# A change to a kernel

A Trainium2 kernel in raw Bass. Each change is traced through the code before it is run; then its result is given, and at the end why.

## The inputs

From the reference program:

~~~python
D_MODEL = 1024
BATCH = 1
SEQ = 256
DEPTH = 2
CHUNK = 64
Q_BLOCK = 128
N_A_LAYERS = DEPTH // 2
N_B_LAYERS = DEPTH - N_A_LAYERS
EPS = 1e-6
NEG = -1e30
A_HEADS = 16
A_HEAD_DIM = D_MODEL // A_HEADS
IDX_HEADS = 8
IDX_DIM = 64
TOPK_MAX = 256
A_IN_COLS = A_HEADS * A_HEAD_DIM + 2 * A_HEAD_DIM + IDX_HEADS * IDX_DIM + IDX_DIM + IDX_HEADS
N_BUCKETS = 32
MAX_DISTANCE = 128
B_HEADS = 16
QK_NOPE = 64
QK_ROPE = 32
QK_DIM = QK_NOPE + QK_ROPE
V_DIM = 64
KV_LORA = 256
Q_LORA = 384
ROPE_THETA = 10000.0
D_FF = 4 * D_MODEL
DEPTH_2 = 1
MLSTM_HEADS = 4
MLSTM_HEAD_DIM = D_MODEL // MLSTM_HEADS
MLSTM_WIDTH = MLSTM_HEADS * MLSTM_HEAD_DIM
MLSTM_CONV = 4
MLSTM_CHUNK = 128
ATTN_GROUPS = ((128, 1), (512, 4), (2048, 16))
ATTN_HEADS_PER_GROUP = 8
ATTN_HEAD_DIM = 64
ATTN_N_GROUPS = len(ATTN_GROUPS)
ATTN_HEADS = ATTN_N_GROUPS * ATTN_HEADS_PER_GROUP
ATTN_WIDTH = ATTN_HEADS * ATTN_HEAD_DIM
ATTN_OUT = ATTN_HEADS_PER_GROUP * ATTN_HEAD_DIM
ATTN_BLOCK = 128
def setup_inputs(seed=0):
    out = dict(first_inputs(seed))
    for name, value in second_inputs(seed + 1).items():
        if name != "x":
            out[name + "_2"] = value
    return out
def setup_inputs(seed=0):
    import zlib
    import numpy as np
    out = dict(_drawn_inputs(seed))
    spreads = {}
    factors = {'a_q_norm': 8.0,
     'a_k_norm': 8.0,
     'kv_norm': 8.0,
     'kv_lora_norm': 8.0,
     'k_norm': 8.0,
     'b_attn_norm': 8.0,
     'b_q_lora_norm': 8.0,
     'b_q_norm': 8.0,
     'norm_mix_g_2': 8.0,
     'conv_b_2': 200.0,
     'mlstm_norm_g_2': 47.006,
     'norm_ffn_g_2': 6.544,
     'rel_bias_2': 2.9,
     'norm_final_g_2': 20.171}
    for name, (base, spread) in spreads.items():
        noise = np.random.default_rng([zlib.crc32(name.encode()), seed]).standard_normal(out[name].shape)
        drawn = base * np.exp(spread * noise) if base else spread * noise
        out[name] = __import__('jax').numpy.asarray(drawn.astype(out[name].dtype))
    for name, factor in factors.items():
        out[name] = (out[name] * factor).astype(out[name].dtype)
    return out
~~~

## The kernel

This version passes the check below. Parts that the changes do not touch are left out, as marked.

~~~python
from contextlib import ExitStack
import math
import numpy as np
import concourse.bass as bass
from concourse import mybir
F32 = mybir.dt.float32
F32R = mybir.dt.float32r
BF16 = mybir.dt.bfloat16
ALU = mybir.AluOpType
ACT = mybir.ActivationFunctionType
AX = mybir.AxisListType.X
P = 128
# ... lines 13 to 41 left out
N_RAW, N_SPLIT = 2, 3
SLOT = 2048
# ... lines 44 to 81 left out
def program(nc, t):
# ... lines 83 to 87 left out
    with ctx:
        raw = [sb(f"raw{i}", [P, SLOT]) for i in range(N_RAW)]
        whi = [sb(f"whi{i}", [P, SLOT], F32R) for i in range(N_SPLIT)]
        wlo = [sb(f"wlo{i}", [P, SLOT], F32R) for i in range(N_SPLIT)]
# ... lines 92 to 110 left out
        down_raw = sb("down_raw", [P, 3072])
# ... lines 112 to 115 left out
        tab_a = nc.dram_tensor("tab_a", (16, 512), F32, kind="Internal")
        tab_c = nc.dram_tensor("tab_c", (24, 512), F32, kind="Internal")
        skew_a = nc.dram_tensor("skew_a", (16, P, SEQ), F32, kind="Internal")
        skew_c = nc.dram_tensor("skew_c", (24, P, SEQ), F32, kind="Internal")
# ... lines 120 to 154 left out
        for j in range(2):
            for half in range(2):
                add(f"q{j}{'ab'[half]}", [(0, 4, 512, 0, 512, w_in[:, 4 * half:4 * half + 4, A_Q + 512 * j:A_Q + 512 * j + 512])],
                    SLOT, "dve" if j == half == 0 else "pool")
        for j in range(4):
            rows(f"wo{j}", kview(t["a_w_o"][0]), 2 * j, 2, D)
        up = [kview(t["mlp_w_up"][i]) for i in range(2)]
        down = [kview(t["mlp_w_down"][i]) for i in range(2)]
        first_of = {}
        def mlp_chunks(i):
# ... lines 165 to 170 left out
            for x, (kind, j) in enumerate(seq):
                lo = "pool" if x < 2 else "dve"
                if kind == "u":
# ... lines 174 to 192 left out
        def halves_of(name, j, c0):
            for half in range(2):
                add(f"{name}{j}{'ab'[half]}", [(0, 4, 512, 0, 512, w_in2[:, 4 * half:4 * half + 4, c0 + 512 * j:c0 + 512 * j + 512])],
                    SLOT, "pool" if (name, j) == ("vm", 0) else "dve")
# ... lines 197 to 218 left out
        wg, wu, wd = kview(t["w_gate_2"][0]), kview(t["w_up_2"][0]), kview(t["w_down_2"][0])
        first_of["ffn"] = len(chunks)
# ... lines 221 to 225 left out
        for x, (kind, j) in enumerate(seq):
            lo = "pool" if x < 2 else "dve"
            if kind == "d":
                rows(f"ffn.d{j}", wd, 2 * j, 2, D, down=(2, j))
            else:
                cols(f"ffn.{kind}{j}", wg if kind == "g" else wu, STEP * j, STEP, lo=lo)
        NC = len(chunks)
        index = {c["name"]: n for n, c in enumerate(chunks)}
        raw_sem = [sem(f"weights_landed{i}") for i in range(N_RAW)] + [sem(f"down_weights_landed{i}") for i in range(2)]
        hi_sem = sem("weight_high_ready")
        lo_sem = {"pool": sem("weight_low_ready_pool"), "dve": sem("weight_low_ready_dve")}
        landed, count = [0] * NC, [0] * (N_RAW + 2)
        low, low_n = [0] * NC, {"pool": 0, "dve": 0}
        high, raw_of, split_of = [0] * NC, [0] * NC, [None] * NC
# ... lines 240 to 242 left out
        for c in range(NC):
            chunk = chunks[c]
            if chunk["down"]:
                raw_of[c] = N_RAW + chunk["down"][1] % 2
            else:
                raw_of[c] = n_ring % N_RAW
# ... lines 249 to 251 left out
                if name == "ffn.g0":
                    turn_of = at_split + 1
                if name.startswith("ffn."):
# ... lines 255 to 263 left out
            prev_raw[c] = last_raw.get(raw_of[c])
            last_raw[raw_of[c]] = c
            count[raw_of[c]] += 16 * len(chunk["loads"])
            landed[c] = count[raw_of[c]]
# ... lines 268 to 304 left out
        plan("first_weights_high_ready", ["A.first"])
# ... lines 306 to 389 left out
        down_sum = sem("down_weight_sums_step")
        down_high_raw, down_high_sum = sem("down_weight_high_ready"), sem("down_sum_high_ready")
        down_low_raw, down_low_sum = sem("down_weight_low_ready"), sem("down_sum_low_ready")
        seven_done = sem("down_seven_read")
        def down_chunk(s, p):
            return index[f"ffn.d{p}"]
        def whole_count(s, p):
            return sum(n for t_, n in down_steps.items() if t_ < s) + p + 1
        def sums_count(s, p):
            return sum(n - 1 for t_, n in down_steps.items() if t_ < s) + p + 1
# ... lines 400 to 431 left out
        down_hi = [down_split[:, 7168 * j:7168 * j + 3584] for j in range(2)]
        down_lo = [down_split[:, 7168 * j + 3584:7168 * j + 7168] for j in range(2)]
        wsum = area(14336, 4, 512)
        raw_bufs = [raw[0][:, :], raw[1][:, :], down_raw[:, 0:SLOT], area(16384, SLOT)]
        hidden = down_raw[:, SLOT:SLOT + 1024]
# ... lines 437 to 497 left out
        def _(pe):
# ... lines 499 to 515 left out
            def feature_major(name, x, b, n=256, kt=KT, ready=None, between=None):
                c = index[name]
# ... lines 518 to 534 left out
            def token_major(name, x, b, n=256, kt=KT, ready=None):
                c = index[name]
# ... lines 537 to 564 left out
            def residual_step(tag, j, x, ready, quarters=(0, 1, 2, 3)):
                names = [f"{tag}.res{i}" for i in range(4)]
                c = index[f"{tag}{j}"]
# ... lines 568 to 637 left out
            def seven_products(s, p, order, loop=None, start=False, closing=None, part=None):
                def count(at):
                    return along([at(x) for x in loop[0]], loop[1]) if loop else at(p)
                if part in (None, 0):
                    pe.wait_ge(down_low_raw, count(lambda x: whole_count(s, x)))
                    pe.wait_ge(down_low_sum, count(lambda x: sums_count(s, x)))
                    pe.wait_ge(hidden_low, count(lambda x: whole_count(s, x)))
                wh, wl = [w[p % 2].rearrange("p (a n) -> p a n", n=512) for w in (down_hi, down_lo)]
# ... lines 646 to 653 left out
            def four_products(s, n):
# ... lines 655 to 657 left out
                wh, wl = [w[p % 2][:, 0:2 * D].rearrange("p (k n) -> p k n", n=D) for w in (down_hi, down_lo)]
# ... lines 659 to 794 left out
            c = index["kvwi"]
            hi, lo = slot(c, KT, 200)
            pe.wait_ge(*done["A.first"])
# ... lines 798 to 849 left out
            def queries(j, banks, before_last=None):
                outs = [open_bank(f"q{j}.{blk}", b) for blk, b in enumerate(banks)]
                for part in range(2):
                    c = index[f"q{j}{'ab'[part]}"]
# ... lines 854 to 916 left out
            for part in range(2):
                c = index[f"dq{'ab'[part]}"]
# ... lines 919 to 935 left out
            for part in range(2):
                c = index[f"dkv{'ab'[part]}"]
# ... lines 938 to 961 left out
            def queries_b(j, banks, between=None):
                c = index[f"uq{j}"]
# ... lines 964 to 974 left out
            def keys_values(g, banks):
                c = index[f"ukv{g}"]
# ... lines 977 to 1049 left out
            def token_part(name, part, banks, ready=None):
# ... lines 1051 to 1053 left out
                c = index[f"{name}{'ab'[part]}"]
# ... lines 1055 to 1093 left out
            c = index["if"]
# ... lines 1095 to 1225 left out
            c0 = first_of["ffn"]
            for b in (4, 6):
                pe.wait_ge(read_sem[b], uses[b])
            def wide_step(name, b, lo_count, free, ready=None):
                c = index[f"ffn.{name}"]
# ... lines 1231 to 1242 left out
            for p in range(NF):
                for w in range(2):
                    chunk_done[index[f"ffn.{'gu'[w]}{p}"]] = (gu_full, 2 * p + w + 1)
# ... lines 1246 to 1252 left out
            wide_step("g1", 5, low[index["ffn.g1"]], None)
            wide_step("u1", 7, low[index["ffn.u1"]], None)
# ... lines 1255 to 1261 left out
            def ffn_turn(p, loop=None, closing=None, cut_at=3):
                def count(at):
                    return along([at(x) for x in loop[0]], loop[1]) if loop else at(p)
                wide_step(f"g{p + 1}", 0, count(lambda x: low[index[f"ffn.g{x + 1}"]]), (hidden_step, count(free_up)))
                seven_products(2, p, SEVEN[:cut_at], loop, False, closing, 0)
                wide_step(f"u{p + 1}", 0, count(lambda x: low[index[f"ffn.u{x + 1}"]]),
                          (gate_scaled, count(lambda x: x + 2)))
                seven_products(2, p, SEVEN[cut_at:], loop, False, closing, 1)
            ffn_turn(1)
            with pe.Fori(0, 3) as r:
                for q in range(2):
                    ps_ = [2 + 2 * y + q for y in range(3)]
                    ffn_turn(ps_[0], (ps_, r))
            ffn_turn(8)
            ffn_turn(9, None, "F", 2)
            four_products(2, "F")
        @block.sync
        def _(sp):
            for b in range(NB):
                sp.dma_start(hres[:, b, :], t["x"][0, b * P:b * P + P, :]).then_inc(s_x[b], 16)
            def load(c):
                for off, k, n, col, w, src in chunks[c]["loads"]:
                    dst = raw_bufs[raw_of[c]][:, off:off + k * n].rearrange("p (k n) -> p k n", n=n)
                    sp.dma_start(dst[:, :, col:col + w], src).then_inc(raw_sem[raw_of[c]], 16)
            def freed(cs, r=None):
                users = [prev_raw[c] for c in cs]
                if chunks[users[0]]["down"]:
                    semaphore, values = down_low_raw, [whole_count(*chunks[x]["down"]) for x in users]
                else:
                    semaphore, values = lo_sem[chunks[users[0]]["lo"]], [low[x] for x in users]
                sp.wait_ge(semaphore, values[0] if r is None else along(values, r))
            started = set()
            def static(c):
                if c in started:
                    return
                started.add(c)
                if chunks[c]["down"] == (2, 0):
                    sp.wait_ge(*full["pb1.1"])
                if chunks[c]["down"] == (2, 1):
                    sp.wait_ge(*done["C.m3.lo"])
                if prev_raw[c] is not None:
                    freed([c])
                load(c)
            def ring(cs, view, row0, is_down, r):
                c = cs[0]
                freed(cs, r)
                j0 = row0[0]
                dj = row0[1] - row0[0]
                dst = raw_bufs[raw_of[c]]
                if is_down:
                    src = view[:, bass.ds(r * (2 * dj) + 2 * j0, 2), :]
                    dst = dst.rearrange("p (k n) -> p k n", n=D)
                else:
                    src = view[:, :, bass.ds(r * (STEP * dj) + STEP * j0, STEP)]
                    dst = dst.rearrange("p (k n) -> p k n", n=STEP)
                sp.dma_start(dst, src).then_inc(raw_sem[raw_of[c]], 16)
            off, k, n, col, w, src = first_weights(0)[0]
            dst = raw[0][:, off:off + k * n].rearrange("p (k n) -> p k n", n=n)
            sp.dma_start(dst[:, :, col:col + w], src).then_inc(s_first, 16)
            static(0)
            for dst, src in tab_loads:
                sp.dma_start(dst, src).then_inc(s_tab_const, 16)
            static(1)
            c = 2
            while c < NC:
                name = chunks[c]["name"]
                if name in ("mlp0.u0", "mlp1.u0"):
                    i = int(name[3])
                    for x in range(c, c + 7):
                        static(x)
                    with sp.Fori(0, 4) as r:
                        for q in range(3):
                            for w in range(2):
                                turns = [c + 7 + 6 * y + 2 * q + w for y in range(4)]
                                js = [3 + 3 * y + q + (1 - w) for y in range(4)]
                                ring(turns, down[i] if w else up[i], js, w == 1, r)
# ... lines 1338 to 1351 stand in the diff
                    static(c)
                    if name == "co3":
                        static(index["ffn.d0"])
                    c += 1
                    if name == "q0b":
                        for dst, src in const_loads:
                            sp.dma_start(dst, src).then_inc(s_const, 16)
            sp.wait_ge(*full["co.res3"])
            sp.dma_start(fin_g, t["norm_final_g_2"].partition_broadcast(P)).then_inc(s_fing, 16)
            for b, half in ((0, 0), (0, 1), (1, 0)):
                sp.wait_ge(*done[f"Z.out{b}{half}"])
                sp.dma_start(t["out"][0, b * P:b * P + P, 512 * half:512 * half + 512],
                             fin[:, b, 512 * half:512 * half + 512]).then_inc(s_out, 16)
            sp.wait_ge(s_out, 64)
        @block.gpsimd
        def _(pool):
            pool.wait_ge(s_ones, 1)
            for dst, src in vrow_loads:
                pool.dma_start(dst, src).then_inc(s_vrow_pool, 16)
            n_pool = [0]
            def run(ins, then=None):
                if then is None:
                    n_pool[0] += 1
                    then = (pool_step, n_pool[0])
                ins.then_inc(then[0], 1)
                pool.wait_ge(*then)
            T = nc.gpsimd.tensor_tensor
            def turn_tables():
                pool.wait_ge(s_const, 16 * N_CONST)
                for half in range(2):
                    g = ropeg[:, 16 * half:16 * half + 16].unsqueeze(1).to_broadcast([P, 8, 16])
                    v = rope[:, :, 64 * half:64 * half + 64].rearrange("p a (b d) -> p a b d", d=16)
                    for blk in range(NB):
                        run(T(v[:, blk, :, :], v[:, blk, :, :], g[:, 0:4, :], ALU.mult))
            def rotate_key():
                for blk in range(NB):
                    pool.wait_ge(*done[f"B.ckv{blk}"])
                for blk in range(NB):
                    parts = []
                    for half, name in ((0, "Ra"), (1, "Rb")):
                        x = B["ckv"][:, blk, 256 + 16 * half:272 + 16 * half].unsqueeze(1).to_broadcast([P, 4, 16])
                        v = rope[:, blk, 64 * half:64 * half + 64].rearrange("p (b d) -> p b d", d=16)
                        run(T(B[name][:, blk, :].rearrange("p (b d) -> p b d", d=16), v, x, ALU.mult))
                run(T(B["R"], B["Ra"], B["Rb"], ALU.add), done["B.R"])
            def scale_key_rope(g):
                pool.wait_ge(*done[f"B.kfr{g}"])
                for blk in range(NB):
                    k = B["k"][:, blk, 1024 * g:1024 * g + 1024].rearrange("p (h d) -> p h d", d=P)[:, :, NOPE:P]
                    c = 16 * g + 8 * blk
                    run(T(k, B["R"][:, blk:blk + 1, :].to_broadcast([P, 8, 64]), up2(kfr[:, c:c + 8], 64), ALU.mult),
                        done[f"B.kr{g}"] if blk else None)
            def square_queries(j):
                for blk in range(NB):
                    pool.wait_ge(*read[f"uq{j}.{blk}"])
                    if j:
                        pool.wait_ge(*done[f"B.qsum{j - 1}{blk}"])
                    q = B["q"][:, blk, 512 * j:512 * j + 512].rearrange("p (h d) -> p h d", d=P)[:, :, 0:QK_DIM]
                    run(T(B["qsq"][:, blk, :].rearrange("p (h d) -> p h d", d=QK_DIM), q, q, ALU.mult), done[f"B.qsq{j}{blk}"])
            def scale_queries(j):
                pool.wait_ge(*done[f"A.q.rs{j}"])
                for blk in range(NB):
                    q = A["q"][:, blk, 512 * j:512 * j + 512].rearrange("p (h d) -> p h d", d=A_DIM)
                    run(nc.gpsimd.tensor_tensor(q, q, up2(hr[:, blk * 16 + 8 * j:blk * 16 + 8 * j + 8], A_DIM), ALU.mult),
                        done[f"A.qn{j}"] if blk else None)
            for c in range(NC):
                if chunks[c]["name"] in ("wo0", "wo1"):
                    scale_queries(int(chunks[c]["name"][2]))
                if chunks[c]["name"] == "dqb":
                    turn_tables()
                if chunks[c]["name"] == "ukv1":
                    rotate_key()
                if chunks[c]["name"] == "uq1":
                    square_queries(0)
                if chunks[c]["name"] == "uq2":
                    scale_key_rope(0)
                if chunks[c]["name"] == "bo0":
                    scale_key_rope(1)
                    square_queries(1)
                    square_queries(2)
                if chunks[c]["down"] or chunks[c]["lo"] != "pool":
                    continue
                n = chunks[c]["n"]
                pool.wait_ge(hi_sem, high[c])
                step = n // 4 if chunks[c]["name"][0:2] in ("dk", "uq", "uk", "bo") else n
                for at in range(0, n, step):
                    ins = T(wlo[split_of[c]][:, at:at + step], raw_bufs[raw_of[c]][:, at:at + step],
                            f(whi[split_of[c]][:, at:at + step]), ALU.subtract)
                ins.then_inc(lo_sem["pool"], 1)
            pool.wait_ge(s_fing, 16)
            for b, half in ((0, 0), (0, 1), (1, 0)):
                pool.wait_ge(*read[f"F.res{2 * b + half}"])
                v = slice(512 * half, 512 * half + 512)
                run(T(fin[:, b, v], hres[:, b, v], fin_g[:, v], ALU.mult), done[f"Z.g{b}{half}"])
        @block.scalar
        def _(act):
            n_act = [0]
            def run(out, in_, func, then=None, **kw):
                ins = nc.scalar.activation(out, in_, func, **kw)
                if then is None:
                    n_act[0] += 1
                    then = (act_step, n_act[0])
                ins.then_inc(then[0], 1)
                act.wait_ge(*then)
            next_split = [0]
            def split_one(c, landed_value, done_pair):
                act.wait_ge(raw_sem[raw_of[c]], landed_value)
                if done_pair is not None:
                    act.wait_ge(*done_pair)
                n = chunks[c]["n"]
                nc.scalar.activation(whi[split_of[c]][:, 0:n], raw_bufs[raw_of[c]][:, 0:n], ACT.Copy).then_inc(hi_sem, 1)
            def split_static(c):
                split_one(c, landed[c], None if prev_split[c] is None else chunk_done[prev_split[c]])
            def down_high(s, p, loop=None):
                def count(at):
                    return along([at(x) for x in loop[0]], loop[1]) if loop else at(p)
                c = down_chunk(s, p)
                if p == down_steps[s] - 1:
                    act.wait_ge(raw_sem[raw_of[c]], landed[c])
# ... lines 1470 to 1483 stand in the diff
                last = p == down_steps[s] - 1
                act.wait_ge(hidden_step, count(lambda x: hidden_count(s, x, 1 if last else 4)))
                if p >= 2:
                    act.wait_ge(seven_done, count(lambda x: sums_count(s, x - 2)))
                v = slice(0, 512) if last else slice(P, 1024)
                nc.scalar.activation(hidden_hi[p % 2][:, v], hidden[:, v], ACT.Copy).then_inc(hidden_high, 1)
            def first_copy(n):
                act.wait_ge(*full[f"{n}.M1"])
                nc.scalar.activation(wsum[:, 0, :], psum[:, 4, :], ACT.Copy).then_inc(read[f"{n}.M1"][0], 1)
            def split_to(name_or_index):
                last = index[name_or_index] if isinstance(name_or_index, str) else name_or_index
                while next_split[0] <= min(last, NC - 1):
                    c = next_split[0]
                    if not chunks[c]["down"]:
                        split_static(c)
                    next_split[0] += 1
            def ahead(name):
                split_to(index[name] + 2)
            def evac(name, out, func=ACT.Copy, **kw):
                ahead(name.split(".")[0])
                act.wait_ge(*full[name])
                run(out, bank_view(name, out), func, read[name], **kw)
            def bank_view(name, out):
                n = int(np.prod(out.shape[1:]))
                v = psum[0:out.shape[0], bank[name], 0:n]
                if len(out.shape) == 3:
                    v = v.rearrange("p (a b) -> p a b", b=out.shape[2])
                return v
            def final_norm():
                run(spare, ident[:, 0:1], ACT.Sqrt)
                for b in range(NB):
                    for i in (2 * b, 2 * b + 1):
                        act.wait_ge(*read[f"F.res{i}"])
                        run(junk[:, b, (i % 2) * 512:(i % 2) * 512 + 512], hres[:, b, (i % 2) * 512:(i % 2) * 512 + 512],
                            ACT.Square, done[f"Z.ss{b}"] if i % 2 else None, accum_out=ss4[:, i:i + 1])
                    act.wait_ge(*done[f"Z.ms{b}"])
                    run(sd[:, b:b + 1], ss4[:, 2 * b:2 * b + 1], ACT.Sqrt, done[f"Z.sd{b}"],
                        bias=ms[:, b:b + 1], scale=1.0 / D)
                act.wait_ge(*done["Z.rs1"])
                run(fin[:, 1, 512:D], fin[:, 1, 512:D], ACT.Copy, done["Z.out11"], scale=rs[:, 1:2])
                act.dma_start(t["out"][0, P:SEQ, 512:D], fin[:, 1, 512:D]).then_inc(s_out, 16)
            def late_norm(n, tag, behind_high=None):
                for k in range(KT):
                    if k % 4 < 2:
                        act.wait_ge(*full[f"{n}.xT{2 * (k // 4) + k % 2}"])
                    else:
                        act.wait_ge(*done[f"{n}.lo{k - 2}"])
                    at = ((k % 4) // 2) * 256
                    nc.scalar.activation(xA[:, 0, k, :], psum[:, late_bank[n][2 * (k // 4) + k % 2], at:at + 256],
                                         ACT.Copy, scale=vec(gain_of[n][0] + k)).then_inc(done[f"{n}.hi{k}"][0], 1)
                if behind_high is not None:
                    split_to(behind_high)
                for b in range(NB):
                    for i in (2 * b, 2 * b + 1):
                        run(late_junk, hres[:, b, (i % 2) * 512:(i % 2) * 512 + 512],
                            ACT.Square, done[f"{n}.ss{b}"] if i % 2 else None, accum_out=ss4[:, i:i + 1])
            def high(name, out, src_name):
                act.wait_ge(*full[src_name])
                run(out, bank_view(src_name, out), ACT.Copy, done[name])
            def mlp(i):
                n = f"M{i}"
                c0, b0 = first_of[f"mlp{i}"], i * NM
                split_to(c0 + 1)
                late_norm(n, ("wo", "bo")[i])
                def step(u_count, sq_count, j2, j3, splits):
                    act.wait_ge(up_full, u_count)
                    nc.scalar.activation(half_buf[:, j2, :].rearrange("p (a b) -> p a b", b=SEQ),
                                         psum[:, 4 + 2 * j2:6 + 2 * j2, SEQ:512], ACT.Copy).then_inc(half_done, 1)
                    if splits:
                        split_one(*splits[0])
                    act.wait_ge(sq_done, sq_count)
                    nc.scalar.activation(xC[:, 1024 * j3:1024 * j3 + 512], sqr_buf, ACT.Copy).then_inc(hhi_done, 1)
                    if splits:
                        split_one(*splits[1])
                def static(p):
                    a = c0 + 1 + 2 * p
                    step(b0 + p + 1, b0 + p + 1, p % 2, p % 3,
                         [(c, landed[c], chunk_done[prev_split[c]]) for c in (a + 1, a + 2)] if p < NM - 1 else None)
                for p in range(3):
                    static(p)
                with act.Fori(0, 2) as r:
                    for q in range(6):
                        ps_ = [3 + 6 * y + q for y in range(2)]
                        splits = []
                        for w in (1, 2):
                            cs = [c0 + 1 + 2 * p + w for p in ps_]
                            assert len({chunk_done[prev_split[c]][0] for c in cs}) == 1
                            splits.append((cs[0], along([landed[c] for c in cs], r),
# ... lines 1572 to 1575 left out
                static(NM - 1)
# ... lines 1577 to 1586 left out
            for k in range(KT):
# ... lines 1588 to 1591 left out
                nc.scalar.activation(xA[:, 0, k, :], psum[:, k % 4, (k // 4) * 256:(k // 4) * 256 + 256], ACT.Copy,
                                     scale=gain_a[:, k:k + 1]).then_inc(done[f"A.hi{k}"][0], 1)
                if k == 3:
                    act.wait_ge(s_first, 32)
                    run(whi[0][:, 0:800], raw[0][:, 0:800], ACT.Copy, done["A.first"])
            act.wait_ge(raw_sem[0], landed[0])
            nc.scalar.activation(whi[0][:, 800:1600], raw[0][:, 800:1600], ACT.Copy).then_inc(hi_sem, 1)
# ... lines 1599 to 1613 left out
            def evac_a(name, out, **kw):
                act.wait_ge(*full[name])
                run(out, bank_view(name, out), ACT.Copy, read[name], **kw)
# ... lines 1617 to 1623 left out
            run(vecs[:, :], psum[:, bank["vecs"], 0:V_ROWS], ACT.Copy, read["vecs"])
# ... lines 1625 to 1659 left out
            def out_high(L, g):
                act.wait_ge(*full[f"{L}.oT{g}"])
                v = xA[:, 0, 2 * g:2 * g + 2, :]
                run(v, bank_view(f"{L}.oT{g}", v), ACT.Copy, done[f"{L}.oT{g}.hi"])
# ... lines 1664 to 1685 left out
            def between_a(h):
                if h == 2:
                    query_turned(2)
                if h == 4:
                    act.wait_ge(*full["tab_c"])
                    run(lrow_c, psum[0:24, bank["tab_c"], :], ACT.Copy, read["tab_c"])
# ... lines 1692 to 1700 left out
            for g, (x, v) in enumerate(((xB, V_B), (xA, V_KV))):
                for k in range(KT):
# ... lines 1703 to 1709 left out
                    nc.scalar.activation(x[:, 0, k, :], psum[:, late_bank["B"][2 * (k // 4) + k % 2], at:at + 256],
                                         ACT.Copy, scale=vec(v + k)).then_inc(done[f"B.{'qk'[g]}hi{k}"][0], 1)
# ... lines 1712 to 1715 left out
            def latent_high(nt):
                act.wait_ge(*full[f"B.z{nt}"])
                run(cqT[:, 0, nt, :], psum[:, bank[f"B.z{nt}"], 0:SEQ], ACT.Copy, done[f"B.z{nt}.hi"], scale=vec(V_LQ + nt))
# ... lines 1719 to 1725 left out
            def copy_queries(j, blk):
# ... lines 1727 to 1731 left out
                run(q[:, :, 0:QK_DIM], src, ACT.Copy)
                run(q[:, :, QK_DIM:P], src[:, :, NOPE:QK_DIM], ACT.Copy, read[f"uq{j}.{blk}"])
            def keys_values(g, i):
# ... lines 1735 to 1737 left out
                run(B["v"][:, blk, 512 * g + 256 * (i % 2):512 * g + 256 * (i % 2) + 256].rearrange("p (h d) -> p h d", d=V_DIM),
                    src[:, :, NOPE:P], ACT.Copy, scale=cks[:, blk:blk + 1])
# ... lines 1740 to 1749 left out
            def keys_turned(u):
                act.wait_ge(*full[f"B.kT{u}"])
                run(B["kT"][:, 2 * u:2 * u + 2, :], bank_view(f"B.kT{u}", B["kT"][:, 0:2, :]), ACT.Copy, read[f"B.kT{u}"],
# ... lines 1753 to 1760 left out
            for blk in range(NB):
                act.wait_ge(*full[f"B.dkv{blk}"])
                run(B["ckv"][:, blk, :], psum[:, bank[f"B.dkv{blk}"], 0:288], ACT.Copy, done[f"B.ckv{blk}"])
            split_to("ukv0")
            for k in range(2):
                act.wait_ge(*full[f"B.cT{k}"])
                run(ckvT[:, 0, k, :], psum[:, bank[f"B.cT{k}"], 0:SEQ], ACT.Copy, done[f"B.cT{k}.hi"], scale=vec(V_LKV + k))
# ... lines 1768 to 1801 left out
            split_to(index["vm0a"] + 1)
# ... lines 1803 to 1809 left out
            run(row_scale, psum[:, bank["C.rs"], 0:SEQ], ACT.Copy, read["C.rs"])
# ... lines 1811 to 1815 left out
            def token_copy(name):
                j = int(name[-1])
                for blk in range(NB):
# ... lines 1819 to 1822 left out
                    run(out, bank_view(f"{name}.{blk}", out), ACT.Copy, read[f"{name}.{blk}"], scale=late_scale[:, blk:blk + 1])
            token_copy("vm0")
            split_to("qm1")
            for c in range(8):
                at = index["qm0"] + 2 * c
# ... lines 1828 to 1852 left out
            def mlstm_tail(h):
                act.wait_ge(*done[f"C.rec{h}"])
                for blk in range(NB):
                    run(C["hm"][:, blk, h * 256:h * 256 + 256], psum[:, bank[f"C.n{h}{blk}"], 0:256], ACT.Copy,
# ... lines 1857 to 1872 left out
            for k in range(KT):
                if k % 2 == 0:
                    act.wait_ge(*full[f"C.hT{k // 2}"])
                run(xB[:, 0, k, :], psum[:, bank[f"C.hT{k // 2}"], (k % 2) * 256:(k % 2) * 256 + 256], ACT.Copy,
# ... lines 1877 to 1888 left out
            def turned_copy(h):
                act.wait_ge(*full[f"C.h{h}.T2"])
                run(C["PT1"][:, h % 2, :], psum[:, bank[f"C.h{h}.T2"], 0:384], ACT.Copy, read[f"C.h{h}.T2"])
            def out_high_c(i):
                act.wait_ge(*read[f"C.y{i}"])
                run(xC[:, 256 * i:256 * i + 256], C["y"], ACT.Copy, done[f"C.ybT{i}.hi"])
# ... lines 1895 to 1908 left out
            for i in range(4):
                at = index["g0"] + 2 * i
# ... lines 1911 to 1927 left out
            for k in range(4):
                act.wait_ge(*done[f"C.m{k}"])
                run(xA[:, 0, 2 * k:2 * k + 2, :].rearrange("p a b -> p (a b)"), C["m"][:, k % 2, :], ACT.Copy,
                    done[f"C.m{k}.hi"])
            ahead("co3")
            c0 = first_of["ffn"]
# ... lines 1934 to 1940 left out
            run(rs_row, psum[:, bank["F.rs"], 0:SEQ], ACT.Copy, read["F.rs"])
            def count(at, p, loop):
                return along([at(x) for x in loop[0]], loop[1]) if loop else at(p)
            def ahead_of(loop, n=1):
                return ([x + n for x in loop[0]], loop[1]) if loop else None
            def gate_silu(p, loop=None):
                act.wait_ge(gate_scaled, count(lambda x: x + 1, p, loop))
                nc.scalar.activation(gate_buf, gate_buf, ACT.Silu).then_inc(silu_done, 1)
            def split_loop(cs, r):
                pairs = [chunk_done[prev_split[c]] for c in cs]
                split_one(cs[0], along([landed[c] for c in cs], r), (pairs[0][0], along([v for _, v in pairs], r)))
            def ffn_step(p, loop=None):
                hidden_copy(2, p, loop)
                down_high(2, p + 1, ahead_of(loop))
                gate_silu(p + 1, ahead_of(loop))
                for w in "gu":
                    if loop:
                        split_loop([index[f"ffn.{w}{x + 2}"] for x in loop[0]], loop[1])
                    elif p < NF - 2:
                        split_static(index[f"ffn.{w}{p + 2}"])
# ... lines 1961 to 1974 left out
        def _(dve):
# ... lines 1976 to 1985 left out
            def low_part(c, hi_value=None):
                dve.wait_ge(hi_sem, high[c] if hi_value is None else hi_value)
                n = chunks[c]["n"]
                V.tensor_tensor(wlo[split_of[c]][:, 0:n], raw_bufs[raw_of[c]][:, 0:n], f(whi[split_of[c]][:, 0:n]),
                                ALU.subtract).then_inc(lo_sem["dve"], 1)
            def low_of(name):
                low_part(index[name])
# ... lines 1993 to 2003 left out
            def weight_sums(s, p, loop=None):
                def step(k, ins):
                    ins.then_inc(down_sum, 1)
                    at = [3 * sums_count(s, x) - 3 + k for x in (loop[0] if loop else (p,))]
                    dve.wait_ge(down_sum, along(at, loop[1]) if loop else at[0])
                c = down_chunk(s, p)
                at = [landed[down_chunk(s, x)] for x in (loop[0] if loop else (p,))]
                dve.wait_ge(raw_sem[raw_of[c]], along(at, loop[1]) if loop else at[0])
                b = raw_bufs[raw_of[c]].rearrange("p (a n) -> p a n", n=512)
                step(1, V.tensor_tensor(wsum[:, 0:2, :], b[:, 0:1, :].to_broadcast([P, 2, 512]), b[:, 1:3, :], ALU.add))
                step(2, V.tensor_tensor(wsum[:, 2, :], b[:, 1, :], wsum[:, 1, :], ALU.add))
                V.tensor_tensor(wsum[:, 3, :], b[:, 3, :], wsum[:, 2, :], ALU.add).then_inc(down_sum, 1)
            def sum_low(s, p, loop=None):
                at = [sums_count(s, x) for x in (loop[0] if loop else (p,))]
                dve.wait_ge(down_high_sum, along(at, loop[1]) if loop else at[0])
                V.tensor_tensor(down_lo[p % 2][:, 1536:3584], wsum.rearrange("p a n -> p (a n)"),
                                f(down_hi[p % 2][:, 1536:3584]), ALU.subtract).then_inc(down_low_sum, 1)
            def raw_low(s, p, loop=None):
                at = [whole_count(s, x) for x in (loop[0] if loop else (p,))]
                dve.wait_ge(down_high_raw, along(at, loop[1]) if loop else at[0])
                a, n = (0, SLOT) if p == down_steps[s] - 1 else (512, 1536)
                V.tensor_tensor(down_lo[p % 2][:, 0:n], raw_bufs[N_RAW + p % 2][:, a:a + n], f(down_hi[p % 2][:, 0:n]),
                                ALU.subtract).then_inc(down_low_raw, 1)
# ... lines 2027 to 2111 left out
            def mlp(i, before_it):
# ... lines 2113 to 2130 left out
                def static(p):
                    a = c0 + 1 + 2 * p
                    step(b0 + p + 1, b0 + p + 1, b0 + p if b0 + p else None, p % 2, p % 3, [(c, high[c]) for c in (a + 1, a + 2)] if p < NM - 1 else None)
                for p in range(3):
                    static(p)
# ... lines 2136 to 2141 left out
                static(NM - 1)
# ... lines 2143 to 2408 left out
            next_low = [index["qm0"]]
            def low_to(c):
                while next_low[0] <= min(c, index["co3"]):
                    low_part(next_low[0])
                    next_low[0] += 1
            def low_ahead(name):
                low_to(index[name] + 2)
# ... lines 2416 to 2440 left out
            low_to(index["qm1"])
            dve.wait_ge(*read["C.rs"])
            for c in range(8):
                at = index["qm0"] + 2 * c
# ... lines 2445 to 2545 left out
            def gate_scale(h):
                dve.wait_ge(*full[f"g{h}.0"])
                run(V.tensor_tensor(C["gate"][:, 2 * h:2 * h + 2, :], bk(f"g{h}.0", 0, 512).rearrange("p (a b) -> p a b", b=SEQ),
                                    rows2, ALU.mult), read[f"g{h}.0"])
# ... lines 2550 to 2552 left out
                if i:
                    dve.wait_ge(*done[f"C.ybT{i - 1}.lo"])
                run(V.tensor_tensor(C["y"], bk(f"C.y{i}", 0, SEQ), C["rd"], ALU.mult), read[f"C.y{i}"])
            def out_low_c(i):
                dve.wait_ge(*done[f"C.ybT{i}.hi"])
                run(V.tensor_tensor(xC[:, 1024 + 256 * i:1280 + 256 * i], C["y"], f(xC[:, 256 * i:256 * i + 256]), ALU.subtract),
                    done[f"C.ybT{i}.lo"])
            for name in ("va0a", "va0b", "va1a", "va1b", "va2a"):
                low_ahead(name)
            logit_max(0)
            logit_max(1)
            low_ahead("va2b")
            low_to(index["g2"])
            for i in range(4):
                at = index["g0"] + 2 * i
                gate_scale(2 * i)
                for h in (2 * i, 2 * i + 1):
                    for n in range(2):
                        turned_copy(h, n)
                low_to(at + 3)
                gate_scale(2 * i + 1)
                if i < 3:
                    logit_max(2 * i + 2)
                    logit_max(2 * i + 3)
                out_normed(i)
                low_to(at + 4)
                out_low_c(i)
            def merged_low(k):
                hi_lo = [xA[:, i, 2 * k:2 * k + 2, :].rearrange("p a b -> p (a b)") for i in range(2)]
                low_plain(f"C.m{k}.hi", hi_lo[1], hi_lo[0], C["m"][:, k % 2, :], done[f"C.m{k}.lo"])
            gate = C["gate"].rearrange("p a b -> p (a b)")
            for j in range(4):
                low_ahead(f"pa{j}")
                dve.wait_ge(*done[f"C.gate{j // 2}"])
                dve.wait_ge(*full[f"pa{j}.0"])
                run(V.tensor_tensor(C["pa"][:, 2 * j:2 * j + 2, :].rearrange("p a b -> p (a b)"), bk(f"pa{j}.0", 0, 512),
                                    gate[:, 512 * j:512 * j + 512], ALU.mult), read[f"pa{j}.0"])
            for k in range(4):
                low_ahead(f"pb{k // 2}")
                name = f"pb{k // 2}.{k % 2}"
                m = C["m"][:, k % 2, :]
                dve.wait_ge(*done[f"C.gate{2 + k // 2}"])
                dve.wait_ge(*full[name])
                run(V.tensor_tensor(m, bk(name, 0, 512), gate[:, 2048 + 512 * k:2560 + 512 * k], ALU.mult), read[name])
                run(V.tensor_tensor(m, m, C["pa"][:, 2 * k:2 * k + 2, :].rearrange("p a b -> p (a b)"), ALU.add),
                    done[f"C.m{k}"])
                if k:
                    merged_low(k - 1)
            merged_low(3)
            low_ahead("co3")
            c0 = first_of["ffn"]
            late_norm("F", "co", c0 + 2)
            low_part(c0 + 3)
            dve.wait_ge(*read["F.rs"])
            def count(at, p, loop):
                return along([at(x) for x in loop[0]], loop[1]) if loop else at(p)
            def ahead_of(loop, n=1):
                return ([x + n for x in loop[0]], loop[1]) if loop else None
            def gate_scale(p, loop=None):
                dve.wait_ge(gu_full, count(lambda x: 2 * x + 1, p, loop))
                V.tensor_tensor(gate_buf.rearrange("p (a b) -> p a b", b=SEQ),
                                psum[:, (4, 5)[p] if p < 2 else 0, :].rearrange("p (a b) -> p a b", b=SEQ),
                                rs_row.unsqueeze(1).to_broadcast([P, 2, SEQ]), ALU.mult).then_inc(gate_scaled, 1)
            def product(p, loop=None):
                dve.wait_ge(gu_full, count(lambda x: 2 * x + 2, p, loop))
                dve.wait_ge(silu_done, count(lambda x: x + 1, p, loop))
                if p:
                    dve.wait_ge(hidden_low, count(lambda x: whole_count(2, x - 1), p, loop))
                V.tensor_tensor(hidden[:, 0:512], psum[:, (6, 7)[p] if p < 2 else 0, :], gate_buf,
                                ALU.mult).then_inc(hidden_step, 1)
                dve.wait_ge(hidden_step, count(lambda x: hidden_count(2, x, 1), p, loop))
            def ffn_step(p, loop=None):
                product(p, loop)
                hidden_sums(2, p, loop)
# ... lines 2627 to 2636 stand in the diff
                    elif p < NF - 2:
# ... lines 2638 to 2645 stand in the diff
                for q in range(2):
                    ps_ = [2 + 2 * y + q for y in range(3)]
                    ffn_step(ps_[0], (ps_, r))
            for p in (8, 9):
                ffn_step(p)
            product(NF - 1)
            hidden_rest(2, NF - 1)
            seven_sums("F")
            final_norm()
_INS = ["x", "rel_bias", "a_attn_norm", "a_w_in", "a_q_norm", "a_k_norm", "a_w_o", "kv_norm", "w_dkv",
        "kv_lora_norm", "w_ukv", "k_norm", "b_attn_norm", "b_w_dq", "b_q_lora_norm", "b_w_uq", "b_q_norm", "b_w_o",
        "mlp_norm", "mlp_w_up", "mlp_w_down", "norm_mix_g_2", "w_in_2", "b_gate_if_2", "conv_w_2", "conv_b_2",
        "mlstm_norm_g_2", "w_proj_a_2", "w_proj_b_2", "w_out_2", "norm_ffn_g_2", "w_gate_2", "w_up_2", "w_down_2",
        "rel_bias_2", "norm_final_g_2"]
def kernel(**inputs):
    import concourse.bacc as _bacc
    from concourse.bass_utils import run_bass_kernel_spmd as _run
    nc = _bacc.Bacc("TRN2", target_bir_lowering=False, num_devices=1)
    arrays, tensors = {}, {}
    given = {name: inputs[name] for name in _INS}
    for name, a in list(given.items()) + list(shape_constants().items()):
        a = np.ascontiguousarray(a)
        arrays[f"in_{name}"] = a
        tensors[name] = nc.dram_tensor(f"in_{name}", a.shape, mybir.dt.from_np(a.dtype), kind="ExternalInput").ap()
    tensors["out"] = nc.dram_tensor("out_0", (1, SEQ, D), F32, kind="ExternalOutput").ap()
    program(nc, tensors)
    r = _run(nc, [arrays], core_ids=[0])
    return r.results[0]["out_0"]
~~~

## The check

Each version is built for the chip and then run in the instruction-level simulator with its race detector on. The run must end, and the outputs must be finite and agree with the reference within bounds. A version can fail by a data race, a semaphore race, a deadlock, NaN or inf, wrong values, a read of memory that it has not written, or a refusal by the build. The simulator fills memory that was never written with NaN and refuses most reads of bytes that still belong to an earlier tile.

## Change 1, to the kernel above

~~~diff
--- before.py
+++ after.py
@@ -1338,14 +1338,14 @@
                     static(c + 31)
                     c += 32
                 elif name == "ffn.g0":
-                    for x in range(c, c + 8):
-                        static(x)
+                    for x in range(3):
+                        for kind in ("gud" if x == 0 else "dgu"):
+                            static(index[f"ffn.{kind}{x}"])
                     with sp.Fori(0, 4) as r:
                         for q in range(2):
-                            for w in range(3):
-                                turns = [c + 8 + 6 * y + 3 * q + w for y in range(4)]
-                                js = [2 + 2 * y + q + (0 if w == 2 else 1) for y in range(4)]
-                                ring(turns, (wg, wu, wd)[w], js, w == 2, r)
+                            for kind, view, first in (("d", wd, 2), ("g", wg, 3), ("u", wu, 3)):
+                                js = [first + 2 * y + q for y in range(4)]
+                                ring([index[f"ffn.{kind}{j}"] for j in js], view, js, kind == "d", r)
                     static(NC - 1)
                     c = NC
                 else:
@@ -1470,14 +1470,14 @@
                     act.wait_ge(seven_done, sums_count(s, p - 2))
                     nc.scalar.activation(down_hi[p % 2][:, 0:SLOT], raw_bufs[raw_of[c]], ACT.Copy).then_inc(down_high_raw, 1)
                     return
-                act.wait_ge(down_sum, count(lambda x: 3 * sums_count(s, x)))
+                act.wait_ge(raw_sem[raw_of[c]], count(lambda x: landed[down_chunk(s, x)]))
                 if p >= 2:
                     act.wait_ge(seven_done, count(lambda x: sums_count(s, x - 2)))
+                nc.scalar.activation(down_hi[p % 2][:, 0:1536], raw_bufs[raw_of[c]][:, 512:SLOT],
+                                     ACT.Copy).then_inc(down_high_raw, 1)
+                act.wait_ge(down_sum, count(lambda x: 3 * sums_count(s, x)))
                 nc.scalar.activation(down_hi[p % 2][:, 1536:3584], wsum.rearrange("p a n -> p (a n)"),
                                      ACT.Copy).then_inc(down_high_sum, 1)
-                act.wait_ge(raw_sem[raw_of[c]], count(lambda x: landed[down_chunk(s, x)]))
-                nc.scalar.activation(down_hi[p % 2][:, 0:1536], raw_bufs[raw_of[c]][:, 512:SLOT],
-                                     ACT.Copy).then_inc(down_high_raw, 1)
             def hidden_copy(s, p, loop=None):
                 def count(at):
                     return along([at(x) for x in loop[0]], loop[1]) if loop else at(p)
@@ -2627,10 +2627,10 @@
                 if p < NF - 2:
                     weight_sums(2, p + 1, ahead_of(loop))
                 hidden_rest(2, p, loop)
+                raw_low(2, p + 1, ahead_of(loop))
+                gate_scale(p + 1, ahead_of(loop))
                 if p < NF - 2:
                     sum_low(2, p + 1, ahead_of(loop))
-                gate_scale(p + 1, ahead_of(loop))
-                raw_low(2, p + 1, ahead_of(loop))
                 for w in "gu":
                     if loop:
                         low_loop([index[f"ffn.{w}{x + 2}"] for x in loop[0]], loop[1])
@@ -2638,8 +2638,8 @@
                         low_part(index[f"ffn.{w}{p + 2}"])
             gate_scale(0)
             weight_sums(2, 0)
+            raw_low(2, 0)
             sum_low(2, 0)
-            raw_low(2, 0)
             for p in range(2):
                 ffn_step(p)
             with dve.Fori(0, 3) as r:
~~~

### Trace

1. Hunks in diff order.
 - Sync, `ffn.g0` branch: the eight static loads become nine named ones, and the ring loop issues d, g, u per turn. It touches `raw_bufs[0..3]`, `raw_sem[0..3]`, and the waits in `freed`.
 - Scalar, `down_high`: the copy of the raw columns into `down_hi[p % 2][:, 0:1536]` moves ahead of the `down_sum` wait and the wsum copy.
 - Vector, `ffn_step`: `raw_low` and `gate_scale` move ahead of `sum_low`.
 - Vector, prologue: `raw_low(2, 0)` moves ahead of `sum_low(2, 0)`.

2. Which chunks did the old sync code load? Tensor runs `ffn_turn(1)`, then 2..7, 8 and 9, and a turn asks for `g{p + 1}`, so g and u run 0..10. `static(NC - 1)` loads the last chunk. The old loop put g and u at `js` = 3+2y+q (3..10) and d at 2+2y+q (2..9). That is 24 ring loads. The eight statics were therefore g0..g2, u0..u2, d0, d1, and the last one is d10: 33 loads for 33 chunks.

3. Which chunks does the new code load? x=0 gives g0, u0, d0; d0 already started after `co3`, so `started` skips it. x=1 gives d1, g1, u1. x=2 gives d2, g2, u2. In the loop, `("d", wd, 2)` with y=0, q=0 gives js [2, 4, 6, 8], so trip r=0 starts with d2. Middle trip r=2 has d6, g7, u7, then d7, g8, u8. Last trip r=3 has d8, g9, u9, then d9, g10, u10. That is 9 + 24 + 1 = 34 loads for 33 chunks, with d2 loaded twice.

4. Does anything suppress the second d2? `started` is consulted only in `static`; `ring` calls `freed` and then `sp.dma_start`. So the load is emitted.

5. Does a wait separate the two loads? d2 lives in buffer N_RAW + 0 = 2, `down_raw[:, 0:SLOT]`. `static(d2)` waits `down_low_raw` for `whole_count(2, 0)`, because d0 was the prior user. `ring` at r=0 waits for the same value of the same semaphore, already met. Between them only g2 and u2 are issued, waiting on low parts of earlier ring chunks; neither waits for d2 to land or be read. Sync never waits on `raw_sem[2]` here.

6. Does queue order cover it? The Trainium skill's DMA page says two DMAs through the same engine are not ordered in their writes, and only the completion semaphore gives order. So two DMAs write the same 128 x 2048 fp32 area unordered, a write-write conflict. Readers conflict as well: `weight_sums(2, 2)` in `ffn_step(1)` and the scalar copy for p=2 wait for `landed[d2]`, while the repeat may still be writing.

7. The semaphore. `raw_sem[2]` gets 16 from each copy, so `landed[d2]` can be met by a mixture of the two DMAs' increments; the same page warns of two DMAs in flight sharing one semaphore. Afterwards the count is 16 ahead: the wait for `landed[d4]` is met by the repeat of d2, before d4 lands. The vector and scalar engines would then read d2's bytes, or bytes being replaced, as d4. The values are identical in the repeat itself, so wrong numbers come only from d4 onward.

8. Could the earlier d1 and d2 block progress? d1 waits `done["C.m3.lo"]`, produced by `merged_low(3)` before the vector engine needs any ffn chunk, and g0 and u0 are already issued. d2 waits for `raw_low(2, 0)`, which needs only d0 and the scalar copy. The split of g2 comes in `ffn_step(0)`, later on that path. No cycle shows in the printed lines.

9. Scalar and vector reorder. The scalar engine now signals `down_high_raw` and then `down_high_sum`; the vector engine takes raw then sum in the ffn, and `weight_sums` precedes both. wsum is rewritten only after `sum_low` waited for `down_high_sum`. For p >= 2, `seven_done` still precedes the write of `down_hi`. For p < 2 the raw copy loses the earlier `down_sum` wait; what shares those bytes then is in left-out lines, so that stays open. Operands remain as before.

10. Weighing. The duplicate d2 load is certain on every schedule. Its first consequence is a second unordered write to `raw_bufs[2]` at trip r=0, with the ambiguous increments on `raw_sem[2]` close behind; wrong values follow only if the run continues. Forecast: a data race on the down-weight buffer, with a semaphore race as the alternative report.

Verdict before the run: it fails with a data race (chance of passing: 3 in 100).

### Result

The version failed with a data race.

~~~text
RaceCondition: Single-core race (core 0)
WRITE(down_raw) without proper synchronization with prior op WRITE(down_raw) that updates down_weights_landed0 to 32, but this WRITE only waited on down_weights_landed0 >= 16. Both are SDMA packets (numbered per (queue, engine) ring, over the whole run, in the order their producers registered them): prior is packets on HWDGE queue of SP (qSPDynamicHW) engines 0,1,2,3,4,5,6,7,8,9,10,11,12,13,14,15 (#166 on engine 0); current is packets on HWDGE queue of SP (qSPDynamicHW) engines 0,1,2,3,4,5,6,7,8,9,10,11,12,13,14,15 (#169 on engine 0): same ring (engine 0), but no packet from #166 up to (not in [cut]
Prior Instruction I-6910 :  SP DMACopy wait:S[down_weight_low_ready]>=1 out=[dt.float32@down_raw_set:[[3072, 128], [1024, 2], [1, 1024]]] in=[dt.float32@in_w_down_2_set+524288:[[1024, 128], [131072, 2], [1, 1024]]] queue=qSPDynamicHW mode=Copy oob_is_err=True cce_op=AluOpType.bypass single_packet=False ant_dge_precooked=True  update:S[down_weights_landed0]+=16
Current Instruction I-6933 :  SP DMACopy out=[dt.float32@down_raw_set:[[3072, 128], [1024, 2], [1, 1024]], R64[SP_bcreg0_lo:SP_bcreg0_hi]] in=[dt.float32@in_w_down_2_set:R[SP_tmp_6931][[1024, 128], [131072, 2], [1, 1024]], R64[SP_bcreg0_lo:SP_bcreg0_hi]] queue=qSPDynamicHW mode=Copy oob_is_err=True cce_op=AluOpType.bypass single_packet=False ant_dge_precooked=True  update:S[down_weights_landed0]+=16
~~~

## Trying a fix

Steps 3 to 6 found this: d2 is loaded twice. The prior write (I-6910, raising `down_weights_landed0` to 32) is `static`'s d2; I-6933 is `ring`'s first d2 on `down_raw`. Removing the static copy leaves the uniform loop intact. The message is cut at "not in".

~~~diff
--- before.py
+++ after.py
@@ -1340,5 +1340,5 @@
                 elif name == "ffn.g0":
                     for x in range(3):
-                        for kind in ("gud" if x == 0 else "dgu"):
+                        for kind in ("gud", "dgu", "gu")[x]:
                             static(index[f"ffn.{kind}{x}"])
                     with sp.Fori(0, 4) as r:
~~~

The statics become eight, the ring issues 24 and `static(NC - 1)` one: 33 loads for 33 chunks, so each `landed` value again belongs to one DMA. The order of g and u is unchanged and d2 still waits for d0's low part. The open risk is the scalar copy for p < 2, which lost its `down_sum` wait; left-out users of `down_hi` may race with it. The other moved waits keep their order, so a pass is more likely. Chance of passing: 77 in 100.

The patched version passed the check.

The run confirms that a single load of d2 clears the race; the patched version was not run on a chip. This cures the fault but gives up d2 ahead of g2 and u2. Starting the `"d"` loop at 3 and dropping `static(NC - 1)` is an untried alternative.

"The other moved waits keep their order" is false: `down_sum` now follows `seven_done`. The risk named for p < 2 guessed at left-out lines; no run tested that reorder alone.

## Why change 1 failed

A completion semaphore orders the writes of two DMAs, being on one ring does not: the Trainium skill's DMA page. Before the change d2 came from the loop alone, and each reuse of the buffer waited in `freed` for its previous user. The repeat's wait there asks again for d0's low part, which says nothing of the first d2 copy.

A chip could be harmed (not run): the repeat puts the count 16 ahead, so the wait for d4 at 48 can pass before d4 lands.

The trace in hindsight. The forecast was right. Step 3 decided it by counting the loads, and step 4 by seeing that `ring` ignores `started`; steps 5 and 6 then found no wait between the copies.

One clause in step 7 is false: "wrong numbers come only from d4 onward". By that step's own mixture of increments, 32 can be reached while one engine's share of the first d2 copy is missing, so d2 itself could be read with d0's bytes in it.

Step 8's "needs only d0 and the scalar copy" is also too narrow. `raw_low(2, 0)` stands behind `low_part(c0 + 3)` and `gate_scale(0)` in the vector engine's order, and `gate_scale(0)` waits for the first count of `gu_full`. The g and u chunks of steps 0 and 1 are issued before d2, so its finding of no cycle stands.

Step 7's second fault, the ambiguous count, is absent from the patched version, which loads d2 once. Step 9 left the p < 2 raw copy open over left-out lines; the patched version keeps that reorder and passed, which settles it for the simulator only.

To carry over. When a prefetch list before a ring loop is rewritten, count the loads per chunk across list and loop: where the repeat waits only for the buffer's previous user, a chunk issued in both is written twice with no wait for the first copy to land. Its landing semaphore also runs one load ahead (16 here) for later waits.
